# A change to a kernel

A Trainium2 kernel in Tile for eight cores. Each change is traced through the code before it is run; then its result is given, and at the end why.

## The inputs

From the reference program:

~~~python
D_MODEL = 1024
BATCH = 1
SEQ = 512
DEPTH = 4
N_MIXERS = 3
GRID_W = 64
D_FF = -(-8 * D_MODEL // (3 * 256)) * 256
NORM_EPS = 1e-6
NEG_INF = -1e30
QBLK = 128
A_GROUPS = ((128, 1), (512, 4), (2048, 16))
A_NG = len(A_GROUPS)
A_HEAD_DIM = 64
A_HEADS = D_MODEL // A_HEAD_DIM
A_QKV = 3 * A_NG * A_HEADS * A_HEAD_DIM
B_HEAD_DIM = 128
B_HEADS = D_MODEL // B_HEAD_DIM
B_KV_HEADS = 2
B_ROPE_THETA = 10000.0
B_QKV = (B_HEADS + 2 * B_KV_HEADS) * B_HEAD_DIM
C_HEADS = 16
C_Q_LORA = 384
C_KV_LORA = 256
C_NOPE = 64
C_ROPE = 32
C_V = 64
C_ROPE_THETA = 10000.0
C_IN = C_Q_LORA + C_KV_LORA + C_ROPE
N_A = (DEPTH + 2) // 3
N_B = (DEPTH + 1) // 3
N_C = DEPTH // 3
kernel_name = 'hybrid_dilated_axial_mla_encoder'
_drawn_inputs = setup_float32
def setup_float32(seed: int = 0) -> dict:
    key = jax.random.key(0)
    ks = jax.random.split(key, 20)
    f32 = jnp.float32
    def w(k, shape, fan_in):
        return jax.random.normal(k, shape, f32) * (fan_in ** -0.5)
    def g(k, shape):
        return 1.0 + 0.05 * jax.random.normal(k, shape, f32)
    return {
        'x': jax.random.normal(ks[0], (BATCH, SEQ, D_MODEL), f32),
        'norm_mix_pre': g(ks[1], (DEPTH, D_MODEL)),
        'norm_mix_post': g(ks[2], (DEPTH, D_MODEL)),
        'norm_ffn_pre': g(ks[3], (DEPTH, D_MODEL)),
        'norm_ffn_post': g(ks[4], (DEPTH, D_MODEL)),
        'ffn_wg': w(ks[5], (DEPTH, D_MODEL, D_FF), D_MODEL),
        'ffn_wu': w(ks[6], (DEPTH, D_MODEL, D_FF), D_MODEL),
        'ffn_wd': w(ks[7], (DEPTH, D_FF, D_MODEL), D_FF),
        'a_wqkv': w(ks[8], (N_A, D_MODEL, A_QKV), D_MODEL),
        'a_wo': w(ks[9], (N_A, A_HEADS * A_HEAD_DIM, D_MODEL), A_HEADS * A_HEAD_DIM),
        'b_wqkv': w(ks[10], (N_B, D_MODEL, B_QKV), D_MODEL),
        'b_qnorm': g(ks[11], (N_B, B_HEAD_DIM)),
        'b_knorm': g(ks[12], (N_B, B_HEAD_DIM)),
        'b_wo': w(ks[13], (N_B, B_HEADS * B_HEAD_DIM, D_MODEL), B_HEADS * B_HEAD_DIM),
        'c_win': w(ks[14], (N_C, D_MODEL, C_IN), D_MODEL),
        'c_qnorm': g(ks[15], (N_C, C_Q_LORA)),
        'c_kvnorm': g(ks[16], (N_C, C_KV_LORA)),
        'c_wuq': w(ks[17], (N_C, C_Q_LORA, C_HEADS * (C_NOPE + C_ROPE)), C_Q_LORA),
        'c_wukv': w(ks[18], (N_C, C_KV_LORA, C_HEADS * (C_NOPE + C_V)), C_KV_LORA),
        'c_wo': w(ks[19], (N_C, C_HEADS * C_V, D_MODEL), C_HEADS * C_V),
    }
def setup_float32(seed=0):
    import zlib
    import numpy as np
    out = dict(_drawn_inputs(seed))
    spreads = {}
    factors = {'b_knorm': 2.848, 'c_qnorm': 8.0}
    for name, (base, spread) in spreads.items():
        noise = np.random.default_rng([zlib.crc32(name.encode()), seed]).standard_normal(out[name].shape)
        drawn = base * np.exp(spread * noise) if base else spread * noise
        out[name] = __import__('jax').numpy.asarray(drawn.astype(out[name].dtype))
    for name, factor in factors.items():
        out[name] = (out[name] * factor).astype(out[name].dtype)
    return out
def setup_inputs():
    return {k: jnp.asarray(v).astype(jnp.bfloat16) for k, v in setup_float32(0).items()}
~~~

## The kernel

This version passes the check below. Parts that the changes do not touch are left out, as marked.

~~~python
import numpy as np
import ml_dtypes
import concourse.bass as bass
from concourse import mybir
BF = mybir.dt.bfloat16
H = mybir.dt.float16
F32 = mybir.dt.float32
I32 = mybir.dt.int32
ACT = mybir.ActivationFunctionType
ALU = mybir.AluOpType
AX = mybir.AxisListType
GROUPS = [list(range(8))]
EPS = 1e-6
DEPTH = 4
FF = 352
def input_shard_spec():
    ax = ("core_a", "core_b", "hbm")
    return {
        "x": (None, ax, None),
        "ffn_wg": (None, None, ax),
        "ffn_wu": (None, None, ax),
        "ffn_wd": (None, ax, None),
        "c_wuq": (None, None, ax),
        "c_wukv": (None, None, ax),
    }
def _bf(a):
    return np.ascontiguousarray(np.asarray(a, dtype=np.float32)).astype(ml_dtypes.bfloat16)
def _hf(a):
    return np.ascontiguousarray(np.asarray(a, dtype=np.float32)).astype(np.float16)
def _pos_tokens():
    p = np.arange(512)
    s, rr, R, i = p // 256, (p // 128) % 2, (p // 16) % 8, p % 16
    return 64 * R + 4 * i + 2 * s + rr
NEG = -60000.0
def _tables():
# ... lines 36 to 58 left out
    for a, pp in enumerate((pos // 64, pos % 64)):
        ang = pp[:, None] * fr[None, :]
        for pr in range(2):
            sli = slice(a * 64 + pr * 32, a * 64 + pr * 32 + 32)
            bc[:, sli] = np.cos(ang)
            bs[:, sli] = np.sin(ang) * (-1 if pr == 0 else 1)
    bc = bc.reshape(4, 128, 128).transpose(1, 0, 2)
    bs = bs.reshape(4, 128, 128).transpose(1, 0, 2)
# ... lines 67 to 77 left out
    return dict(dist=_bf(dist), slopes=slopes, bc=_hf(bc), bs=_hf(bs), cq=_hf(cq), ck=ck,
                ident=_bf(np.eye(128)), identh=_hf(np.eye(128)))
def kernel(tc, ins, outs):
    nc = tc.nc
    T = _tables()
    dr = {k: nc.inline_tensor(v, name="tab_" + k) for k, v in T.items()}
    pid = nc.sync.partition_id()
    with (
        tc.sbuf_pool(name="const", bufs=1) as cp,
        tc.sbuf_pool(name="wts", bufs=1) as wp,
        tc.sbuf_pool(name="work", bufs=2) as kp,
        tc.psum_pool(name="ps", bufs=2) as pp,
        tc.manual_schedule(engines={mybir.EngineType.PE, mybir.EngineType.Activation,
                                    mybir.EngineType.DVE, mybir.EngineType.SP}),
    ):
        V, S, PE = nc.vector, nc.scalar, nc.tensor
        def bank(name, shape=(128, 512), dt=F32, tag="t"):
            return pp.tile(list(shape), dt, name=name, tag=tag, bufs=2 if tag == "t" else 1)
        def bank2(name, shape=(128, 1024)):
            return pp.tile(list(shape), F32, name=name, tag="s", bufs=2)
        anchor = [None]
        def mm(*a, **k):
            anchor[0] = PE.matmul(*a, **k)
        queue, done, credit = [], set(), [0.0]
        clock, hold, events, tasks = [0.0], [0.0], {}, []
        def post(key, lat):
            events[key] = clock[0] + lat
        def spawn(gen, prio, lat=0.0):
            tasks.append([prio, clock[0] + lat, gen, None])
            tasks.sort(key=lambda x: x[0])
        def keep_warm(us):
            n = int(us * 0.85 / 0.135)
            if n > 0:
                ps = bank("warm", (128, 256))
                for _ in range(n):
                    PE.matmul(ps[:], ones[:], warm[:], start=True, stop=True)
        def drive():
            while tasks:
                best, soon = None, None
                for x in tasks:
                    if x[3] is not None:
                        if x[3] not in events:
                            continue
                        x[1], x[3] = max(x[1], events[x[3]]), None
                    if x[1] <= clock[0]:
                        best = x
                        break
                    soon = x[1] if soon is None else min(soon, x[1])
                if best is None:
                    if any(x[0] == 100 and x[3] is not None for x in tasks):
                        keep_warm(soon - clock[0])
                    clock[0] = soon
                    continue
                try:
                    y = next(best[2])
                except StopIteration:
                    tasks.remove(best)
                    continue
                if isinstance(y, str):
                    best[3] = y
                else:
                    clock[0] += y[0]
                    best[1] = clock[0] + y[1]
                    if best[0] == 100:
                        feed(sum(y))
        def run(entry):
            for d in entry[2]():
                if anchor[0] is not None:
                    tc.add_manual_dep(
                        d.ins, anchor[0].ins.name,
                        mybir.DependencyInfo(mybir.DependencyClass.Sync, mybir.DependencyReason.DATA),
                        reason="pace the loads")
        def feed(us):
            credit[0] = min(credit[0] + us * 0.9, 1.5)
            if clock[0] < hold[0]:
                return
            while queue and credit[0] > 0 and (queue[0][1] is None or queue[0][1] in done):
                e = queue.pop(0)
                credit[0] -= e[3]
                run(e)
        def need(key):
            while any(e[0] == key for e in queue):
                run(queue.pop(0))
        def later(key, after, cost, fn):
            queue.append((key, after, fn, cost))
        W, made = {}, {}
        def wtile(key, shape, tag, bufs=1, dt=BF):
            if key not in W:
                W[key] = wp.tile(list(shape), dt, name=key, tag=tag, bufs=bufs)
            return W[key]
        def q_aqkv(l, after=None):
            src = ins["a_wqkv"][l].rearrange("(f p) (c n) -> p f c n", p=128, n=1024)
            for k in (0, 3, 1, 4, 2, 5, 6, 7, 8):
                def fn(k=k):
                    t = wtile(f"aw{l}", [128, 9, 8, 128], "aw")
                    return [nc.sync.dma_start(out=t[:, k], in_=src[:, :, k, bass.ds(pid * 128, 128)])]
                later(f"aqkv{l}", after, 1.5, fn)
        def q_wo(l, src, after=None):
            v = src.rearrange("(f p) n -> p f n", p=128)
            for k in range(8):
                def fn(k=k):
                    t = wtile(f"wo{l}", [128, 8, 1024], "wo", 2)
                    return [nc.sync.dma_start(out=t[:, k, :], in_=v[:, k, :])]
                later(f"wo{l}", after, 0.8, fn)
        def q_ffn(l, after=None):
# ... lines 183 to 185 left out
                    def fn(k=k, hf=hf, v=v):
                        t = wtile(f"{k}{l}", [128, 8, FF], k, 2)
                        return [nc.sync.dma_start(out=t[:, 4 * hf:4 * hf + 4, :], in_=v[:, 4 * hf:4 * hf + 4, :])]
                    later(f"ffn{l}", after, 1.1, fn)
            for m in range(3):
                def fn(m=m):
                    M = 128 if m < 2 else 96
                    t = wtile(f"wd{l}", [128, 3, 1024], "wd", 2)
                    return [nc.sync.dma_start(out=t[0:M, m, :], in_=ins["ffn_wd"][l, m * 128:m * 128 + M])]
                later(f"ffn{l}", after, 0.8, fn)
        def q_const(key, shape, dt, srcs, cost=0.4, after=None):
            def fn():
                t = W[key] = cp.tile(list(shape), dt, name=key)
                return [nc.sync.dma_start(out=o(t), in_=i) for o, i in srcs]
            later(key, after, cost, fn)
        def full(t):
            return t[:]
        xin = kp.tile([64, 1024], BF, name="xin", tag="dsnd")
        nc.sync.dma_start(out=xin[:], in_=ins["x"][0])
        ident = cp.tile([128, 128], BF, name="ident")
        nc.scalar.dma_start(out=ident[:], in_=dr["ident"][:, :])
        S.preload_act_table_set("natural_log_exp_and_others")
        grows = cp.tile([128, 128], BF, name="grows")
# ... lines 209 to 211 left out
        ones = cp.tile([128, 128], BF, name="ones")
        V.memset(ones[:], 1.0)
        warm = cp.tile([128, 256], BF, name="warm")
        V.memset(warm[:], 1.0)
        epst = cp.tile([128, 1], F32, name="epst")
        V.memset(epst[:], EPS)
        onet = cp.tile([128, 1], F32, name="onet")
        V.memset(onet[:], 1.0)
        csnd = [cp.tile([128, 2, 16, 6], H, name=f"csnd{s}") for s in range(2)]
# ... lines 221 to 223 left out
        for _ in range(2):
            run(queue.pop(0))
        def load_dist():
            W["dist"] = kp.tile([128, 2304], BF, name="dist", tag="rc", bufs=1)
            return [nc.sync.dma_start(out=W["dist"][:], in_=dr["dist"][:, :])]
# ... lines 229 to 236 left out
            def fn(c=c, off=off):
                t = wtile("bcw", [128, 8, 1088], "aw")
                return [nc.sync.dma_start(out=t[:, :, 704 + c * 128:704 + (c + 1) * 128], in_=bsrc[:, :, bass.ds(off, 128)])]
# ... lines 240 to 249 left out
            def fn(k=k):
                t = W["bcw"]
                return [nc.sync.dma_start(out=t[:, 2 * k:2 * k + 2, 0:672], in_=wsrc[:, 2 * k:2 * k + 2, :])]
# ... lines 253 to 265 left out
        h_res = cp.tile([128, 2, 8, 32], F32, name="h_res")
        def coll(out, in_, stream=None, **kw):
            with tc.collective(replica_groups=GROUPS, shared_outs=[out], sems=1, stream=stream) as cc:
                inc = cc.remote_dma_broadcast_einops(out, in_, remote_sem=cc.sems[0], **kw)
                cc.wait_inc(cc.sems[0], inc, acquire=[out])
        def rsqrt(out, ms, n):
            S.activation(out, ms, ACT.Ln, bias=epst[0:out.shape[0], :], scale=1.0 / n)
            S.activation(out, out, ACT.Exp, scale=-0.5)
        def gain(a, l):
            return gains[:, a, l, :].unsqueeze(2).to_broadcast([128, 8, 32])
        def square(src, name):
            sq = kp.tile([128, 8, 32], BF, name=name + "sq", tag="sq")
            S.activation(sq[:], src, ACT.Square)
            return sq
        def mean_r(sq, ms, name):
            for f in range(8):
                mm(ms, ones[:], sq[:, f, :], start=(f == 0), stop=(f == 7))
            r = kp.tile([128, 32], F32, name=name + "r", tag="nr")
            rsqrt(r[:], ms, 1024)
            return r[:].unsqueeze(1).to_broadcast([128, 8, 32])
        def post_norm(ps, s, a, l, ms, name, out=None):
            sq = square(ps, name)
            yg = kp.tile([128, 8, 32], F32, name=name + "yg", tag="yg")
            V.tensor_tensor(yg[:], ps, gain(a, l), ALU.mult)
            yield 0.0, 0.5
            r = mean_r(sq, ms, name)
            V.tensor_tensor(yg[:], yg[:], r, ALU.mult)
            V.tensor_tensor(h_res[:, s] if out is None else out, yg[:], h_res[:, s], ALU.add)
            yield 0.25, 1.3
        def pre_norm(s, a, l, out, ms, name):
            sq = square(h_res[:, s], name)
            hg = kp.tile([128, 8, 32], F32, name=name + "hg", tag="hg")
            V.tensor_tensor(hg[:], h_res[:, s], gain(a, l), ALU.mult)
            hold[0] = max(hold[0], clock[0] + 3.0)
            yield 0.0, 0.5
            r = mean_r(sq, ms, name)
            return V.tensor_tensor(out, hg[:], r, ALU.mult)
        def send_y(s, a, l, yt, ms, name, key):
            snd = kp.tile([128, 2, 128], H, name=name + "snd", tag="snd")
            sent = yield from pre_norm(s, a, l, snd[:].rearrange("p a (i f) -> p f (a i)", f=8), ms, name)
            if key[0:2] == "y0":
                anchor[0] = sent
            coll(yt[:, 2 * s:2 * s + 2].rearrange("p a r i f -> p a r (i f)"), snd[:],
                 repeat="R p a c -> S p a R c", stream=f"s{s}")
            yield 0.25, 0.0
            post(key, 3.5)
            hold[0] = max(hold[0], clock[0] + 1.5)
        def new_yt(name):
            return kp.tile([128, 4, 8, 16, 8], H, name=name, tag="yt")
        def setcols(yt, s, f):
            return yt[:, 2 * s:2 * s + 2, :, :, f].rearrange("p a r i -> p (a r i)")
        def clscols(yt, r, f):
            return yt[:, r, :, :, f].rearrange("p r i -> p (r i)")
        hps = bank("hps")
        for f in range(8):
            mm(hps[:, f * 64:(f + 1) * 64], xin[:, f * 128:(f + 1) * 128],
               ident[0:64, 0:64].rearrange("p (i r) -> p r i", r=4), start=True, stop=True)
        hv = hps[:].rearrange("p (f s i) -> p s f i", f=8, s=2)
        for s in range(2):
            V.tensor_copy(h_res[:, s], hv[:, s])
        gps = bank("gps", (128, 128), BF)
        PE.transpose(gps[:], grows[:], ident[:])
        gains = cp.tile([128, 4, 4, 8], F32, name="gains")
        V.tensor_copy(gains[:], gps[:].rearrange("p (a l f) -> p a l f", a=4, l=4))
        yt = new_yt("yt0")
        for s in range(2):
            spawn(send_y(s, 0, 0, yt, bank(f"m0s{s}", tag="oc"[s])[:, 0:32], f"m0s{s}", f"y0{s}"), s)
        keep_warm(1.0)
        drive()
        keep_warm(3.5)
        def prep_bias():
            need("identh")
            bias = cp.tile([128, 2, 4, 768], H, name="bias")
            dist, slopes = W["dist"], W["slopes"]
            for h in range(2):
                c = h * 3
                V.tensor_scalar(bias[:, h, :, 0:512], dist[:, 0:2048].rearrange("p (r k) -> p r k", r=4),
                                slopes[:, c:c + 1], NEG, op0=ALU.mult, op1=ALU.max)
                for g in (1, 2):
                    V.tensor_scalar(bias[:, h, :, 384 + g * 128:512 + g * 128],
                                    dist[:, 1920 + g * 128:2048 + g * 128].unsqueeze(1).to_broadcast([128, 4, 128]),
                                    slopes[:, c + g:c + g + 1], NEG, op0=ALU.mult, op1=ALU.max)
            return bias
        def expo(src, Wd, scale, mx, nm):
            P = kp.tile([128, Wd], H, name="P" + nm, tag="P", bufs=3)
            sm = kp.tile([128, 2], F32, name="sm" + nm, tag="sm", bufs=4)
            S.activation(P[:], src, ACT.Exp, bias=mx, scale=scale, accum_out=sm[:, 0:1])
            return P, sm
        def soft_plain(sps, Wd, nm):
            mx = kp.tile([128, 1], F32, name="mx" + nm, tag="mx", bufs=4)
            V.tensor_reduce(mx[:], sps[:, 0:Wd], AX.X, ALU.max, negate=True)
            return expo(sps[:, 0:Wd], Wd, 1.0, mx[:], nm)
        def attention(l, nsub, score, soft, pv, nb, us):
            osnd = kp.tile([128, 2, 8, 32], H, name=f"osnd{l}", tag="osnd")
            orcv = kp.tile([128, 2, 8, 32], H, name=f"orcv{l}", tag="orcv")
            y2 = new_yt(f"y2{l}")
            made["y2"] = y2
            units = [(r, h) for r in range(4) for h in range(nsub)]
            n = len(units)
            P, sc, tps, PT, ops = {}, {}, {}, {}, {}
            def scores(k):
                r, h = units[k]
                sc[k] = bank2(f"s{l}{r}{h}")
                score(sc[k], r, h)
            scores(0)
            yield 0.3 * us, 0.0
            for k in range(n + 3):
                if k + 1 < n:
                    scores(k + 1)
                if k < n:
                    r, h = units[k]
                    P[k] = soft(sc.pop(k), r, h, f"{l}{r}{h}")
                    yield 0.25 * us, 0.0
                if 0 <= k - 3 < n:
                    r, h = units[k - 3]
                    s, rr = r // 2, r % 2
                    if rr == 0 and h == 0:
                        ops[s] = bank(f"o{l}{s}", (128, 2, 128), tag="o")
                    pv(ops[s], rr, r, h, PT.pop(k - 3))
                    if rr == 1 and h == nsub - 1:
                        S.copy(osnd[:, s].rearrange("p R (a i) -> p a R i", a=2),
                               ops[s][:].rearrange("p a (R i) -> p a R i", R=8))
                        coll(orcv[:, s], osnd[:, s], rearrange="R p S i -> S p R i", stream=f"s{s}")
                        hold[0] = max(hold[0], clock[0] + 1.5)
                        spawn(chain_o(l, s, orcv, y2), 2 * l, 2.4)
                    yield 0.25 * us, 0.0
                if 0 <= k - 2 < n:
                    PT[k - 2] = kp.tile([128, nb, 128], H, name=f"PT{l}{k}", tag="PT", bufs=3)
                    dst, src = PT[k - 2][:].rearrange("p b q -> p (b q)"), tps.pop(k - 2)
                    if k % 3 == 0 and k < n:
                        V.tensor_copy(dst, src[:])
                    else:
                        S.copy(dst, src[:])
                if 0 <= k - 1 < n:
                    p, sm = P.pop(k - 1)
                    V.reciprocal(sm[:, 1:2], sm[:, 0:1])
                    V.tensor_scalar(p[:], p[:], sm[:, 1:2], None, op0=ALU.mult)
                    tp = tps[k - 1] = bank(f"tp{l}{k}", (128, nb * 128), H)
                    for b in range(nb):
                        anchor[0] = PE.transpose(tp[:, b * 128:(b + 1) * 128], p[:, b * 128:(b + 1) * 128],
                                                 W["identh"][:])
                    yield 0.25 * us, 0.25 * us
        def chain_o(l, s, orcv, y2):
            yield f"c{4 * l + s - 1}"
            need(f"wo{l}")
            wo = W[f"wo{l}"]
            ps = bank(f"y{l}{s}", tag="c")
            yps = ps[:, 0:256].rearrange("p (f i) -> p f i", f=8)
            for f in range(8):
                for R in range(8):
                    mm(yps[:, f, :], wo[:, R, f * 128:(f + 1) * 128], orcv[:, s, R, :], start=(R == 0), stop=(R == 7))
                if f % 2 and f < 7:
                    yield 0.45, 0.0
            if s:
                done.add(f"wo{l}")
            yield from post_norm(yps, s, 1, l, ps[:, 256:288], f"pm{l}{s}")
            yield from send_y(s, 2, l, y2, ps[:, 288:320], f"f{l}{s}", f"f{l}{s}")
            post(f"c{4 * l + s}", 0.0)
        def chain_f(l, s, rc, yt):
            n = 4 * l + 2 + s
            yield f"c{n - 1}"
            ps = bank(f"rs{l}{s}", tag="c")
            for R in range(8):
                mm(ps[:, 0:256], W["identh"][:], rc[:, s, R, :], start=(R == 0), stop=(R == 7))
            fps = ps[:, 0:256].rearrange("p (f i) -> p f i", f=8)
            yield 1.1, 0.0
            if l == 3:
                yield from finish_out(s, fps, ps)
                return
            yield from post_norm(fps, s, 3, l, ps[:, 256:288], f"pf{l}{s}")
            if l == 1:
                yown = kp.tile([128, 8, 32], H, name="yown", tag="yown")
                yield from pre_norm(s, 0, 2, yown[:], ps[:, 288:320], f"m2s{s}")
                yield 0.25, 1.0
                yield from latents(s, yown, yt)
            else:
                yield from send_y(s, 0, l + 1, yt, ps[:, 288:320], f"m{l + 1}s{s}", f"y{l + 1}{s}")
            post(f"c{n}", 0.0)
        def finish_out(s, fps, ps):
            hb = kp.tile([128, 8, 32], BF, name="hb", tag="yown")
            yield from post_norm(fps, s, 3, 3, ps[:, 256:288], f"pf3{s}", out=hb[:])
            ops = bank(f"out{s}", (32, 1024), BF, tag="o")
            for f in range(8):
                PE.transpose(ops[:, f * 128:(f + 1) * 128], hb[:, f, :], ident[:])
            osb = kp.tile([32, 1024], BF, name="osb", tag="dsnd")
            S.copy(osb[:, 0:384], ops[:, 0:384])
            V.tensor_copy(osb[:, 384:1024], ops[:, 384:1024])
            oall = wp.tile([32, 8, 1024], BF, name=f"oall{s}", tag="wo", bufs=2)
            coll(oall[:], osb[:], repeat="R p f -> S p R f", stream=f"s{s}")
            dst = outs[0][0].rearrange("(R i s r) f -> s r i R f", R=8, i=16, s=2, r=2)
            for rr in range(2):
                nc.sync.dma_start(out=dst[s, rr], in_=oall[rr * 16:(rr + 1) * 16])
            post(f"c{14 + s}", 0.0)
            yield 0.3, 0.0
        def mixer_a(l, yt):
            need(f"aqkv{l // 3}")
            li = l // 3
            qT = [kp.tile([128, 512], H, name=f"qT{g}", tag=f"qT{g}", bufs=1) for g in range(3)]
            kT = [kp.tile([128, 512], H, name=f"kT{g}", tag=f"kT{g}", bufs=1) for g in range(3)]
            va = kp.tile([128, 4, 384], H, name="va", tag="va", bufs=1)
            aw = W[f"aw{li}"]
            for s in range(2):
                yield f"y{l}{s}"
                for g in range(3):
                    ps = bank2("qkps")
                    for c in range(2):
                        for f in range(8):
                            if f == 4:
                                yield 0.53, 0.0
                            mm(ps[:, c * 512:c * 512 + 256], aw[:, c * 3 + g, f, :], setcols(yt, s, f),
                               start=(f == 0), stop=(f == 7))
                        yield 0.53, 0.0
                    S.mul(qT[g][:, s * 256:(s + 1) * 256], ps[:, 0:256], 0.125)
                    V.tensor_copy(kT[g][:, s * 256:(s + 1) * 256], ps[:, 512:768])
                    if l == 0 and (s, g) == (1, 0):
                        made["bias"] = prep_bias()
                for rr in range(2):
                    r = 2 * s + rr
                    ps = bank("vps", (128, 384))
                    for f in range(8):
                        if f == 4:
                            yield 0.8, 0.0
                        mm(ps[:].rearrange("p (g n) -> p g n", g=3), clscols(yt, r, f), aw[:, 6:9, f, :],
                           start=(f == 0), stop=(f == 7))
                    if rr:
                        S.copy(va[:, r, :], ps[:])
                    else:
                        V.tensor_copy(va[:, r, :], ps[:])
                    yield 0.8, 0.0
            done.add(f"a{li}")
            bias = made["bias"]
            def score(sps, r, h):
                hs = slice(h * 64, h * 64 + 64)
                rs_ = slice(r * 128, (r + 1) * 128)
                mm(sps[:, 0:512], qT[0][hs, rs_], kT[0][hs, :], start=True, stop=True)
                for g in (1, 2):
                    mm(sps[:, 384 + g * 128:512 + g * 128], qT[g][hs, rs_], kT[g][hs, rs_], start=True, stop=True)
            def soft(sps, r, h, nm):
                mx = kp.tile([128, 1], F32, name="mx" + nm, tag="mx", bufs=4)
                sx = kp.tile([128, 768], F32, name="sx" + nm, tag="sx", bufs=2)
                V.tensor_tensor_reduce(sx[:], sps[:, 0:768], bias[:, h, r], -1.0, 3.0e38, ALU.add, ALU.min, mx[:])
                return expo(sx[:], 768, -1.0, mx[:], nm)
            def pv(ops, rr, r, h, PT):
                o = ops[h * 64:h * 64 + 64, rr, :]
                for b in range(6):
                    g, kb = (0, b) if b < 4 else (b - 3, r)
                    mm(o, va[:, kb, g * 128 + h * 64:g * 128 + h * 64 + 64], PT[:, b, :], start=(b == 0), stop=(b == 5))
            yield from attention(l, 2, score, soft, pv, 6, 1.45)
        def prep_b():
            need("bgain")
            bct, bst, bgain = W["bct"], W["bst"], W["bgain"]
            Ct = cp.tile([128, 4, 2, 128], H, name="Ct")
            St = cp.tile([128, 4, 2, 128], H, name="St")
            for c in range(2):
                V.tensor_tensor(Ct[:, :, c, :], bct[:], bgain[:, c, :].unsqueeze(1).to_broadcast([128, 4, 128]), ALU.mult)
                for pr in range(2):
                    sv = St[:, :, c, :].rearrange("p t (a r f) -> p t a r f", a=2, r=2)[:, :, :, pr, :]
                    bv = bst[:].rearrange("p t (a r f) -> p t a r f", a=2, r=2)[:, :, :, pr, :]
                    gv = bgain[:, c, :].rearrange("p (a r f) -> p a r f", a=2, r=2)[:, :, 1 - pr, :]
                    for a in range(2):
                        V.tensor_tensor(sv[:, :, a], bv[:, :, a], gv[:, a].unsqueeze(1).to_broadcast([128, 4, 32]), ALU.mult)
            return Ct, St
        def mixer_b(l, yt):
            Ct, St = made["b"]
            need("wb")
            wb = W["bcw"]
            qT = kp.tile([128, 512], H, name="bqT", tag="qT0", bufs=1)
            kT = kp.tile([128, 512], H, name="bkT", tag="kT0", bufs=1)
            v = kp.tile([128, 4, 128], H, name="bv", tag="v0", bufs=1)
            for s in range(2):
                yield f"y{l}{s}"
                ss = kp.tile([128, 2, 2], F32, name="bss", tag="bss")
                qr = kp.tile([128, 2, 256], H, name="bqr", tag="bqr")
                for a in range(2):
                    n = 2 * s + a
                    ps = bank2(f"bq{n}")
                    for f in range(8):
                        mm(ps[:, 0:384], clscols(yt, n, f), wb[:, f, 704:1088], start=(f == 0), stop=(f == 7))
                    yield 1.6, 0.0
                    junk = kp.tile([128, 128], BF, name="junk", tag="junk")
                    for c in range(2):
                        S.activation(junk[:], ps[:, c * 128:(c + 1) * 128], ACT.Square, accum_out=ss[:, a, c:c + 1])
                    S.copy(v[:, n, :], ps[:, 256:384])
                    t1 = kp.tile([128, 256], F32, name="bt1", tag="bt1")
                    t2 = kp.tile([128, 256], F32, name="bt2", tag="bt2")
                    V.tensor_tensor(t1[:], ps[:, 0:256], Ct[:, n].rearrange("p c d -> p (c d)"), ALU.mult)
                    pv_ = ps[:, 0:256].rearrange("p (a r f) -> p a r f", a=4, r=2)
                    sv = St[:, n].rearrange("p c (a r f) -> p (c a) r f", a=2, r=2)
                    tv = t2[:].rearrange("p (a r f) -> p a r f", a=4, r=2)
                    for pr in range(2):
                        V.tensor_tensor(tv[:, :, pr, :], pv_[:, :, 1 - pr, :], sv[:, :, pr, :], ALU.mult)
                    V.tensor_tensor(qr[:, a, :], t1[:], t2[:], ALU.add)
                ssf = ss[:].rearrange("p a c -> p (a c)")
                rsqrt(ssf, ssf, 128)
                yield 0.0, 1.8
                dg = kp.tile([128, 2, 2, 128], H, name="bdg", tag="bdg")
                tp = bank(f"bt{s}", (128, 2, 2, 128))
                for a in range(2):
                    for c in range(2):
                        V.tensor_scalar(dg[:, c, a, :], W["identh"][:], ss[:, a, c:c + 1], 128 ** -0.5 if c == 0 else 1.0,
                                        op0=ALU.mult, op1=ALU.mult)
                        mm(tp[:, c, a, :], qr[:, a, c * 128:(c + 1) * 128], dg[:, c, a, :], start=True, stop=True)
                S.copy(qT[:, s * 256:(s + 1) * 256], tp[:, 0].rearrange("p a q -> p (a q)"))
                S.copy(kT[:, s * 256:(s + 1) * 256], tp[:, 1].rearrange("p a q -> p (a q)"))
            def score(sps, r, h):
                mm(sps[:, 0:512], qT[:, r * 128:(r + 1) * 128], kT[:], start=True, stop=True)
            def pv(ops, rr, r, h, PT):
                for b in range(4):
                    mm(ops[:, rr, :], v[:, b, :], PT[:, b, :], start=(b == 0), stop=(b == 3))
            yield from attention(l, 1, score, lambda sps, r, h, nm: soft_plain(sps, 512, nm), pv, 4, 1.1)
        def prep_c():
            need("cqt")
            win, wuq, wukv, crows = W["bcw"], W["wuq"], W["wukv"], W["crows"]
            wrope = cp.tile([128, 3, 128], BF, name="wrope")
            wnope = cp.tile([128, 3, 128], BF, name="wnope")
            wkn = cp.tile([128, 2, 128], BF, name="wkn")
            V.tensor_copy(win[:, :, 672:688], win[:, :, 656:672])
            V.tensor_copy(win[:, :, 688:704], win[:, :, 640:656])
            for h in range(2):
# ... lines 585 to 588 left out
                V.tensor_copy(wrope[:, :, 64 + h * 32 + 16:64 + h * 32 + 32], wuq[:, :, h * 96 + 64:h * 96 + 80])
            cgps = bank("cgps", (128, 5), BF)
            PE.transpose(cgps[:], crows[:], ident[0:5, 0:5])
            cgain = cp.tile([128, 5], F32, name="cgain")
            V.tensor_copy(cgain[:], cgps[:])
            return wrope, wnope, wkn, cgain
        def latents(s, yown, lat):
            win, ckt, cgain = W["bcw"], W["ckt"], made["c"][3]
            ps = bank(f"cl{s}", tag="o")
            lp = ps[:, 0:192].rearrange("p (m i) -> p m i", m=6)
            for m in (5, 0, 1, 2, 3, 4):
                M = 128 if m < 5 else 64
                for f in range(8):
                    mm(lp[0:M, m, :], win[:, f, m * 128:m * 128 + M], yown[:, f, :], start=(f == 0), stop=(f == 7))
                if m % 2:
                    yield 0.45, 0.0
            out = csnd[s][:].rearrange("p a i f -> p f (a i)")
            k1 = kp.tile([32, 2, 32], F32, name="ck1", tag="ck1")
            V.tensor_tensor(k1[:, 0, :], lp[0:32, 5, :], ckt[0:32, s * 32:(s + 1) * 32], ALU.mult)
            V.tensor_tensor(k1[:, 1, :], lp[32:64, 5, :], ckt[32:64, s * 32:(s + 1) * 32], ALU.mult)
            V.tensor_tensor(out[0:32, 5, :], k1[:, 0, :], k1[:, 1, :], ALU.add)
            sq = kp.tile([128, 5, 32], BF, name="csq", tag="csq")
            S.activation(sq[:], lp[:, 0:5, :], ACT.Square)
            hold[0] = max(hold[0], clock[0] + 3.0)
            yield 0.0, 0.6
            r = kp.tile([128, 2, 32], F32, name="cr", tag="cr")
            for k, (a, b) in enumerate(((0, 3), (3, 5))):
                ms = ps[:, 192 + k * 32:224 + k * 32]
                for f in range(a, b):
                    mm(ms, ones[:], sq[:, f, :], start=(f == a), stop=(f == b - 1))
                S.activation(r[:, k, :], ms, ACT.Ln, bias=epst[:], scale=1.0 / (384 if k == 0 else 256))
            S.activation(r[:], r[:], ACT.Exp, scale=-0.5)
            lg = kp.tile([128, 5, 32], F32, name="clg", tag="clg")
            V.tensor_tensor(lg[:], lp[:, 0:5, :], cgain[:].unsqueeze(2).to_broadcast([128, 5, 32]), ALU.mult)
            for k, (a, b) in enumerate(((0, 3), (3, 5))):
                V.tensor_tensor(out[:, a:b, :], lg[:, a:b, :], r[:, k, :].unsqueeze(1).to_broadcast([128, b - a, 32]), ALU.mult)
            coll(lat[:, 2 * s:2 * s + 2].rearrange("p a r i f -> p a r (i f)"),
                 csnd[s][:].rearrange("p a i f -> p a (i f)"),
                 repeat="R p a c -> S p a R c", stream=f"s{s}")
            yield 0.3, 0.0
            post(f"y2{s}", 3.2)
            hold[0] = max(hold[0], clock[0] + 1.5)
            if s:
                done.add("c")
        def mixer_c(l, lat):
            wrope, wnope, wkn, cgain = made["c"]
            wukv, cqt = W["wukv"], W["cqt"]
            qh = [kp.tile([96, 512], H, name=f"cq{h}", tag=f"qT{h}", bufs=1) for h in range(2)]
            kh = [kp.tile([96, 512], H, name=f"ckk{h}", tag=f"kT{h}", bufs=1) for h in range(2)]
            v = kp.tile([128, 4, 128], H, name="cv", tag="v0", bufs=1)
            sc = 96 ** -0.5
            for s in range(2):
                yield f"y{l}{s}"
                ss = slice(s * 256, (s + 1) * 256)
                def lv(f):
                    return lat[:, 2 * s:2 * s + 2, :, :, f].rearrange("p a r i -> p (a r i)")
                p1 = bank2(f"cp1{s}")
                for f in range(3):
                    mm(p1[:, 0:256], wnope[:, f, :], lv(f), start=(f == 0), stop=(f == 2))
# ... lines 648 to 659 left out
                t1 = kp.tile([64, 2, 256], F32, name="cr1", tag="cr1", bufs=1)
# ... lines 661 to 668 left out
            def score(sps, r, h):
                mm(sps[:, 0:512], qh[h][:, r * 128:(r + 1) * 128], kh[h][:], start=True, stop=True)
            def pv(ops, rr, r, h, PT):
                for b in range(4):
                    mm(ops[h * 64:h * 64 + 64, rr, :], v[:, b, h * 64:h * 64 + 64], PT[:, b, :],
                       start=(b == 0), stop=(b == 3))
            yield from attention(l, 2, score, lambda sps, r, h, nm: soft_plain(sps, 512, nm), pv, 4, 1.2)
        def ffn_set(l, s, y2, rc, yt):
# ... lines 677 to 679 left out
            act = kp.tile([128, 3, 256], H, name=f"act{l}{s}", tag="act")
            prev = []
            def product():
                if prev:
                    m, M, sg = prev.pop()
                    V.tensor_tensor(act[0:M, m, :], sg[0:M, 0, :], sg[0:M, 1, :], ALU.mult)
            for m in range(3):
                M = 128 if m < 2 else 96
                gps, ups = bank(f"fg{l}{s}{m}", (128, 256)), bank2(f"fu{l}{s}{m}")
                g, e = (kp.tile([128, 256], F32, name=n, tag=n) for n in ("fg", "fe"))
                sg = kp.tile([128, 2, 256], H, name="fs", tag="fs")
# ... lines 691 to 706 left out
            dsnd = kp.tile([128, 8, 8, 32], H, name=f"dsnd{l}{s}", tag="dsnd")
            outs_ = {}
            def part(f, m):
                M = 128 if m < 2 else 96
                mm(outs_[f], wd[0:M, m, f * 128:(f + 1) * 128], act[0:M, m, :], start=(m == 0), stop=(m == 2))
            def evac(f, n, src, eng):
                o = dsnd[:, :, f:f + n, :].rearrange("p R f i -> p f R i")
                i_ = src.rearrange("p f (R i) -> p f R i", R=8)
                if eng:
                    V.tensor_copy(o, i_)
                else:
                    S.copy(o, i_)
# ... lines 719 to 753 left out
        def main():
            yt = made["yt"]
            for l in range(DEPTH):
                yield from (mixer_a if l in (0, 3) else mixer_b if l == 1 else mixer_c)(l, yt)
                y2 = made["y2"]
                rc = kp.tile([128, 2, 8, 256], H, name=f"rc{l}", tag="rc", bufs=1)
                if l == 1:
                    yt = kp.tile([128, 4, 8, 16, 6], H, name="lat", tag="yt")
# ... lines 762 to 775 left out
~~~

## The check

Each version is built for the chip and then run in the instruction-level simulator with its race detector on. The run must end, and the outputs must be finite and agree with the reference within bounds. A version can fail by a data race, a semaphore race, a deadlock, NaN or inf, wrong values, a read of memory that it has not written, or a refusal by the build. The simulator fills memory that was never written with NaN and refuses most reads of bytes that still belong to an earlier tile. Tile gives a tile its slot at its first write; tiles of one tag take their slots in the order in which the code first writes them, while other ready work may be reordered; a deadlock over slots is found when the kernel is built.

## Change 1, to the kernel above

~~~diff
--- before.py
+++ after.py
@@ -137,7 +137,10 @@
                     best[3] = y
                 else:
                     clock[0] += y[0]
-                    best[1] = clock[0] + y[1]
+                    lat = y[1]
+                    if best[0] < 100 and lat > 0 and not any(x[0] == 100 and x[3] is not None for x in tasks):
+                        lat = lat * 1.3 + 0.4
+                    best[1] = clock[0] + lat
                     if best[0] == 100:
                         feed(sum(y))
         def run(entry):
@@ -367,7 +370,12 @@
                 r, h = units[k]
                 sc[k] = bank2(f"s{l}{r}{h}")
                 score(sc[k], r, h)
+            ops[0] = bank(f"o{l}0", (128, 512), tag="o")
+            def spin(s, n):
+                for _ in range(n):
+                    PE.matmul(ops[s][:, 256:512], ones[:], warm[:], start=True, stop=True)
             scores(0)
+            spin(0, 6)
             yield 0.3 * us, 0.0
             for k in range(n + 3):
                 if k + 1 < n:
@@ -375,16 +383,18 @@
                 if k < n:
                     r, h = units[k]
                     P[k] = soft(sc.pop(k), r, h, f"{l}{r}{h}")
+                    if k < 3:
+                        spin(0, (8, 7, 4)[k])
                     yield 0.25 * us, 0.0
                 if 0 <= k - 3 < n:
                     r, h = units[k - 3]
                     s, rr = r // 2, r % 2
-                    if rr == 0 and h == 0:
-                        ops[s] = bank(f"o{l}{s}", (128, 2, 128), tag="o")
-                    pv(ops[s], rr, r, h, PT.pop(k - 3))
+                    if s and rr == 0 and h == 0:
+                        ops[s] = bank(f"o{l}{s}", (128, 512), tag="o")
+                    pv(ops[s][:, 0:256].rearrange("p (a q) -> p a q", a=2), rr, r, h, PT.pop(k - 3))
                     if rr == 1 and h == nsub - 1:
                         S.copy(osnd[:, s].rearrange("p R (a i) -> p a R i", a=2),
-                               ops[s][:].rearrange("p a (R i) -> p a R i", R=8))
+                               ops[s][:, 0:256].rearrange("p (a R i) -> p a R i", a=2, R=8))
                         coll(orcv[:, s], osnd[:, s], rearrange="R p S i -> S p R i", stream=f"s{s}")
                         hold[0] = max(hold[0], clock[0] + 1.5)
                         spawn(chain_o(l, s, orcv, y2), 2 * l, 2.4)
@@ -464,34 +474,44 @@
             kT = [kp.tile([128, 512], H, name=f"kT{g}", tag=f"kT{g}", bufs=1) for g in range(3)]
             va = kp.tile([128, 4, 384], H, name="va", tag="va", bufs=1)
             aw = W[f"aw{li}"]
-            for s in range(2):
-                yield f"y{l}{s}"
+            def qk(s, g):
+                ps = bank2("qkps")
+                for c in range(2):
+                    for f in range(8):
+                        mm(ps[:, c * 512:c * 512 + 256], aw[:, c * 3 + g, f, :], setcols(yt, s, f),
+                           start=(f == 0), stop=(f == 7))
+                        if f in (3, 7):
+                            yield 0.53, 0.0
+                S.mul(qT[g][:, s * 256:(s + 1) * 256], ps[:, 0:256], 0.125)
+                V.tensor_copy(kT[g][:, s * 256:(s + 1) * 256], ps[:, 512:768])
+            def vals(r, eng):
+                ps = bank("vps", (128, 384))
+                for f in range(8):
+                    if f == 4:
+                        yield 0.8, 0.0
+                    mm(ps[:].rearrange("p (g n) -> p g n", g=3), clscols(yt, r, f), aw[:, 6:9, f, :],
+                       start=(f == 0), stop=(f == 7))
+                if eng:
+                    S.copy(va[:, r, :], ps[:])
+                else:
+                    V.tensor_copy(va[:, r, :], ps[:])
+                yield 0.8, 0.0
+            if l == 0:
                 for g in range(3):
-                    ps = bank2("qkps")
-                    for c in range(2):
-                        for f in range(8):
-                            if f == 4:
-                                yield 0.53, 0.0
-                            mm(ps[:, c * 512:c * 512 + 256], aw[:, c * 3 + g, f, :], setcols(yt, s, f),
-                               start=(f == 0), stop=(f == 7))
-                        yield 0.53, 0.0
-                    S.mul(qT[g][:, s * 256:(s + 1) * 256], ps[:, 0:256], 0.125)
-                    V.tensor_copy(kT[g][:, s * 256:(s + 1) * 256], ps[:, 512:768])
-                    if l == 0 and (s, g) == (1, 0):
+                    for s in range(2):
+                        yield f"y{l}{s}"
+                        yield from qk(s, g)
+                for r in range(4):
+                    yield from vals(r, r > 0)
+                    if r == 1:
                         made["bias"] = prep_bias()
-                for rr in range(2):
-                    r = 2 * s + rr
-                    ps = bank("vps", (128, 384))
-                    for f in range(8):
-                        if f == 4:
-                            yield 0.8, 0.0
-                        mm(ps[:].rearrange("p (g n) -> p g n", g=3), clscols(yt, r, f), aw[:, 6:9, f, :],
-                           start=(f == 0), stop=(f == 7))
-                    if rr:
-                        S.copy(va[:, r, :], ps[:])
-                    else:
-                        V.tensor_copy(va[:, r, :], ps[:])
-                    yield 0.8, 0.0
+            else:
+                for s in range(2):
+                    yield f"y{l}{s}"
+                    for g in range(3):
+                        yield from qk(s, g)
+                    for rr in range(2):
+                        yield from vals(2 * s + rr, rr)
             done.add(f"a{li}")
             bias = made["bias"]
             def score(sps, r, h):
@@ -532,41 +552,50 @@
             qT = kp.tile([128, 512], H, name="bqT", tag="qT0", bufs=1)
             kT = kp.tile([128, 512], H, name="bkT", tag="kT0", bufs=1)
             v = kp.tile([128, 4, 128], H, name="bv", tag="v0", bufs=1)
-            for s in range(2):
-                yield f"y{l}{s}"
-                ss = kp.tile([128, 2, 2], F32, name="bss", tag="bss")
-                qr = kp.tile([128, 2, 256], H, name="bqr", tag="bqr")
-                for a in range(2):
-                    n = 2 * s + a
-                    ps = bank2(f"bq{n}")
-                    for f in range(8):
-                        mm(ps[:, 0:384], clscols(yt, n, f), wb[:, f, 704:1088], start=(f == 0), stop=(f == 7))
-                    yield 1.6, 0.0
-                    junk = kp.tile([128, 128], BF, name="junk", tag="junk")
-                    for c in range(2):
-                        S.activation(junk[:], ps[:, c * 128:(c + 1) * 128], ACT.Square, accum_out=ss[:, a, c:c + 1])
-                    S.copy(v[:, n, :], ps[:, 256:384])
-                    t1 = kp.tile([128, 256], F32, name="bt1", tag="bt1")
-                    t2 = kp.tile([128, 256], F32, name="bt2", tag="bt2")
-                    V.tensor_tensor(t1[:], ps[:, 0:256], Ct[:, n].rearrange("p c d -> p (c d)"), ALU.mult)
-                    pv_ = ps[:, 0:256].rearrange("p (a r f) -> p a r f", a=4, r=2)
-                    sv = St[:, n].rearrange("p c (a r f) -> p (c a) r f", a=2, r=2)
-                    tv = t2[:].rearrange("p (a r f) -> p a r f", a=4, r=2)
-                    for pr in range(2):
-                        V.tensor_tensor(tv[:, :, pr, :], pv_[:, :, 1 - pr, :], sv[:, :, pr, :], ALU.mult)
-                    V.tensor_tensor(qr[:, a, :], t1[:], t2[:], ALU.add)
-                ssf = ss[:].rearrange("p a c -> p (a c)")
-                rsqrt(ssf, ssf, 128)
-                yield 0.0, 1.8
-                dg = kp.tile([128, 2, 2, 128], H, name="bdg", tag="bdg")
-                tp = bank(f"bt{s}", (128, 2, 2, 128))
-                for a in range(2):
-                    for c in range(2):
-                        V.tensor_scalar(dg[:, c, a, :], W["identh"][:], ss[:, a, c:c + 1], 128 ** -0.5 if c == 0 else 1.0,
-                                        op0=ALU.mult, op1=ALU.mult)
-                        mm(tp[:, c, a, :], qr[:, a, c * 128:(c + 1) * 128], dg[:, c, a, :], start=True, stop=True)
-                S.copy(qT[:, s * 256:(s + 1) * 256], tp[:, 0].rearrange("p a q -> p (a q)"))
-                S.copy(kT[:, s * 256:(s + 1) * 256], tp[:, 1].rearrange("p a q -> p (a q)"))
+            def tile_in(n):
+                ps = bank2(f"bq{n}")
+                for f in range(8):
+                    mm(ps[:, 0:384], clscols(yt, n, f), wb[:, f, 704:1088], start=(f == 0), stop=(f == 7))
+                    if f == 3:
+                        yield 0.8, 0.0
+                junk = kp.tile([128, 128], BF, name="junk", tag="junk")
+                ss = kp.tile([128, 2], F32, name="bss", tag="bss")
+                qr = kp.tile([128, 256], H, name="bqr", tag="bqr")
+                for c in range(2):
+                    S.activation(junk[:], ps[:, c * 128:(c + 1) * 128], ACT.Square, accum_out=ss[:, c:c + 1])
+                rsqrt(ss[:], ss[:], 128)
+                t1 = kp.tile([128, 256], F32, name="bt1", tag="bt1")
+                t2 = kp.tile([128, 256], F32, name="bt2", tag="bt2")
+                V.tensor_tensor(t1[:], ps[:, 0:256], Ct[:, n].rearrange("p c d -> p (c d)"), ALU.mult)
+                pv_ = ps[:, 0:256].rearrange("p (a r f) -> p a r f", a=4, r=2)
+                sv = St[:, n].rearrange("p c (a r f) -> p (c a) r f", a=2, r=2)
+                tv = t2[:].rearrange("p (a r f) -> p a r f", a=4, r=2)
+                for pr in range(2):
+                    V.tensor_tensor(tv[:, :, pr, :], pv_[:, :, 1 - pr, :], sv[:, :, pr, :], ALU.mult)
+                V.tensor_tensor(qr[:], t1[:], t2[:], ALU.add)
+                S.copy(v[:, n, :], ps[:, 256:384])
+                yield 0.8, 0.0
+                pend.append((n, ss, qr))
+            def finish():
+                n, ss, qr = pend.pop(0)
+                dg = kp.tile([128, 2, 128], H, name="bdg", tag="bdg")
+                tp = bank(f"bt{n}", (128, 2, 128))
+                for c in range(2):
+                    V.tensor_scalar(dg[:, c, :], W["identh"][:], ss[:, c:c + 1], 128 ** -0.5 if c == 0 else 1.0,
+                                    op0=ALU.mult, op1=ALU.mult)
+                    mm(tp[:, c, :], qr[:, c * 128:(c + 1) * 128], dg[:, c, :], start=True, stop=True)
+                S.copy(qT[:, n * 128:(n + 1) * 128], tp[:, 0, :])
+                S.copy(kT[:, n * 128:(n + 1) * 128], tp[:, 1, :])
+            pend = []
+            for n in range(4):
+                if n % 2 == 0:
+                    yield f"y{l}{n // 2}"
+                yield from tile_in(n)
+                if n != 1:
+                    while len(pend) > 1:
+                        finish()
+            yield 0.0, 1.2
+            finish()
             def score(sps, r, h):
                 mm(sps[:, 0:512], qT[:, r * 128:(r + 1) * 128], kT[:], start=True, stop=True)
             def pv(ops, rr, r, h, PT):
~~~

### Trace

1. Diff inventory.
 - `drive`: non-main latencies become `lat * 1.3 + 0.4` while main is not waiting on an event. No buffer is touched; the order in which generators emit instructions may change.
 - `attention`: `ops[0]` is made early as `(128, 512)` F32, tag "o". `spin` writes columns 256:512 from `ones` and `warm`. `pv` and the `osnd` copy take columns 0:256.
 - `mixer_a`: split into `qk` and `vals`. For l == 0 the loop is g outside s, then four `vals`; `prep_bias` moves after r == 1.
 - `mixer_b`: per-tile `tile_in(n)` and `finish()` with a list `pend`. `bss` becomes `[128, 2]`, `bqr` `[128, 256]`, `bdg` `[128, 2, 128]`, and `bt{n}` `(128, 2, 128)`.

2. `drive`. `lat` is a new local, assigned from `y[1]` before use. `y` is a tuple in this branch, because the string case is taken first. Can the stretched latency break the order between chains? `chain_o` opens with `yield f"c{4 * l + s - 1}"`, `chain_f` with `yield f"c{n - 1}"`, and each ends in a `post`, so the hand-over is by event, not by clock. Only the interleaving with main moves.

3. `spin` and PSUM bits. `ops[s][:, 256:512]` is 256 fp32 columns, bytes 1024 to 2047 of one 2 KiB bank. The stationary operand `ones` is 128 by 128 and the moving operand `warm` is 128 by 256, both bf16 and both memset early. Each spin matmul has `start=True`, and the Trainium skill's PSUM page says that such a matmul clears the written bits of the whole bank over the quadrants written. Does a spin fall inside an open `pv` group? Spins are issued before the loop (6) and at k = 0, 1, 2 (8, 7, 4). The first `pv` needs `0 <= k - 3`, hence k = 3. The matmuls start and finish in program order on TensorE, so no spin follows the first `pv` into `ops[0]`. `ops[1]` gets none.

4. The slot of tag "o", one buffer. Earlier holders when a spin first writes:
 - layer 0: `m0s0`, last read by the `rsqrt` that feeds `y00`, emitted before attention;
 - layer 1: `o01`, already copied into `osnd`;
 - layer 2: `cl1` from `latents`, which posts `y21` at its end, and `mixer_c` yields on that key before attention;
 - layer 3: `o21`.
 `ops[1]` is made at the first s = 1 unit, after the `S.copy` of `ops[0]` was emitted in an earlier trip. No holder waits for a later instruction.

5. Shapes there. `ops[s][:, 0:256].rearrange("p (a q) -> p a q", a=2)` is [128, 2, 128], which `ops[h * 64:h * 64 + 64, rr, :]` indexes. The copy's input `"p (a R i) -> p a R i"` with a = 2, R = 8 gives i = 16, which matches `osnd[:, s]` split as a = 2, i = 16. All 256 columns are written by rr = 0 and 1, on 128 partitions either by two h halves or by one full output.

6. `mixer_a`, l == 0. `yield f"y{l}{s}"` now occurs three times per key; `drive` tests `x[3] not in events` and never deletes a key, so the repeats resume. `qk` writes `qT[g]` and `kT[g]` for all six (g, s), and `vals` writes `va[:, r, :]` for r = 0..3. `qkps` uses bank 0 for c = 0 and bank 1 for c = 1, with `S.mul` and `V.tensor_copy` on separate banks as they read. `prep_bias` still comes before `bias = made["bias"]`, and its `need("identh")` makes sure that the loads have been issued. Those loads depend on `anchor[0]`, a matmul already emitted, so no cycle arises. The l == 3 branch keeps the old order with the same `rr` engine choice.

7. `mixer_b`: tags and lifetimes. `ss` (tag "bss"), `qr` (tag "bqr"), `t1` and `t2` come from `kp`, opened as `tc.sbuf_pool(name="work", bufs=2)`, with no `bufs=` of their own. Two slots each. Who reads them last? `ss` is read by `V.tensor_scalar(dg[:, c, :], W["identh"][:], ss[:, c:c + 1], ...)` and `qr` by `mm(tp[:, c, :], qr[...], dg[:, c, :])`, both in `finish()`.

8. The loop by hand.
 - n = 0: `tile_in(0)` takes bss slot 0 and bqr slot 0; `pend` = [0]. n != 1, but the length is 1, so no `finish`.
 - n = 1: `tile_in(1)` takes slot 1 of both; `pend` = [0, 1]. `if n != 1` is false, so no `finish` although the length is 2.
 - n = 2: after `y11`, `tile_in(2)` is emitted in full. It writes a third `ss` and a third `qr`, with both slots of both tags still waiting for readers not yet emitted. Only then does `while len(pend) > 1` emit `finish` for 0 and for 1.
 Three tiles are therefore alive in two slots.

9. Is there still an order that frees a slot in time? The kernel runs under `tc.manual_schedule` with PE, Activation and DVE named, so those engines take the order of the code. On VectorE, `V.tensor_tensor(qr[:], t1[:], t2[:], ALU.add)` of n = 2 needs the bqr slot of tile 0. That slot is released by the matmuls of `finish(0)`, which read `dg`, written by the `V.tensor_scalar` of `finish(0)`. That instruction stands behind the blocked add on the same queue, which the Trainium skill's TensorE page describes as strict FIFO. The add waits for the matmul, the matmul waits for `dg`, and `dg` waits behind the add.

10. The same closure exists through ScalarE. The `ACT.Square` with `accum_out=ss[:, c:c + 1]` of n = 2 waits for bss slot 0, whose release needs the `V.tensor_scalar` of `finish(0)`, itself behind the blocked add. Could one `finish` before n = 2 have been emitted elsewhere? `finish` is called only in the `n != 1` branch and after the loop, so no. The removed code held one `ss` and one `qr` per s, with the consumers in the same trip, so two slots sufficed there.

11. Rest of `mixer_b`. `bt{n}` is 256 fp32 columns, within one bank of tag "t", and `S.copy` drains it directly. `ss` is an F32 scalar operand, and `qr` and `dg` are both fp16. `qT` and `kT` columns `n * 128` cover 512. The closure name `pend` is bound before the first call. These lines would give the same arithmetic if they ran.

12. Weighing. Steps 2 to 6 close. Steps 8 to 10 give a cycle over the two slots of "bqr" and "bss" in layer 1, fixed by the order of the code and independent of timing. The only doubt is whether the builder may hoist `finish(0)` over the add despite `manual_schedule`. The forecast is a deadlock over slots, expected to be found at build.

Verdict before the run: it deadlocks (chance of passing: 7 in 100).

### Result

The version deadlocked.

~~~text
concourse.bass_interp.DeadlockException: Deadlock detected!
Tile bss_1383 (needed by I-1385, InstActivation from kernel.py::565) is waiting for a slot of tag 'bss' (without tag= or offset=, a tile's tag is its name) of pool 'work' (bufs=2); all of that tag's slots are held by bss_1271, bss_1309.
If the tiles on a line above must be live at the same time, raise bufs= for their tag or give some of them another tag.
Core 0, ins I-1386, InstActivation from kernel.py::565 deadlocked waiting for instruction I-1385, InstActivation from kernel.py::565 to complete in instruction I-1386
Core 0, ins I-1387, InstActivation from kernel.py::275 deadlocked waiting for instruction I-1386, InstActivation from kernel.py::565 to complete in instruction I-1387
Core 0, ins I-1387, InstActivation from kernel.py::275 deadlocked waiting for instruction I-1385, InstActivation from kernel.py::565 to complete in instruction I-1387
Core 0, ins I-1388, InstActivation from kernel.py::276 deadlocked waiting for instruction I-1387, InstActivation from kernel.py::275 to complete in instruction I-1388
Core 0, ins I-1388, InstActivation from kernel.py::276 deadlocked waiting for instruction I-1386, InstActivation from kernel.py::565 to complete in instruction I-1388
Core 0, ins I-1388, InstActivation from kernel.py::276 deadlocked waiting for instruction I-1385, InstActivation from kernel.py::565 to complete in instruction I-1388
Core 0, ins I-1391, InstTensorTensor from kernel.py::569 deadlocked waiting for instruction I-1385, InstActivation from kernel.py::565 to complete in instruction I-1391
Core 0, ins I-1391, InstTensorTensor from kernel.py::569 deadlocked waiting for instruction I-1386, InstActivation from kernel.py::565 to complete in instruction I-1391
Core 0, ins I-1392, InstTensorTensor from kernel.py::574 deadlocked waiting for instruction I-1385, InstActivation from kernel.py::565 to complete in instruction I-1392
Core 0, ins I-1392, InstTensorTensor from kernels/tile_own_b035c
~~~

## Trying a fix

Steps 8 to 10 found this: bss_1383, needed by I-1385, is tile 2's statistic, while bss_1271 and bss_1309 are those of tiles 0 and 1. "bqr" has the same three lifetimes behind the cut message. Both tags need a third slot; an earlier `finish` would undo the deferral.

~~~diff
--- before.py
+++ after.py
@@ -560,6 +560,6 @@
                         yield 0.8, 0.0
                 junk = kp.tile([128, 128], BF, name="junk", tag="junk")
-                ss = kp.tile([128, 2], F32, name="bss", tag="bss")
-                qr = kp.tile([128, 256], H, name="bqr", tag="bqr")
+                ss = kp.tile([128, 2], F32, name="bss", tag="bss", bufs=3)
+                qr = kp.tile([128, 256], H, name="bqr", tag="bqr", bufs=3)
                 for c in range(2):
                     S.activation(junk[:], ps[:, c * 128:(c + 1) * 128], ACT.Square, accum_out=ss[:, c:c + 1])
~~~

Tile 2 takes third slots, and tile 3 reuses those of tile 0, whose readers in `finish(0)` are already emitted. The qr data takes 3 * 512 = 1536 bytes per partition against 2048 before change 1, and "bdg" shrank too, so space should hold. A fault in the spins, the new order of `mixer_a` or the stretched latencies could still lie behind the first one, but the trace of those parts closes. Chance of passing: 88 in 100.

The patched version passed the check.

The run confirms that three slots per tag suffice, though not on a chip, where the patched version was not run. It does not show that "bqr" needs its third slot, as neither line ran alone. The patch cures the fault and keeps the whole change, for one more slot per tag. "an earlier `finish` would undo the deferral" is too broad: dropping `if n != 1` would undo it only around tile 1, and is another place to mend.

## Why change 1 failed

The rule, that a third live tile of a two-slot tag must wait for a release, is in the message. That the release lies behind the wait comes from the code: `tc.manual_schedule` keeps `finish()` for tile 0 after all of `tile_in(2)`. Before the change the readers of `ss` and `qr` came in the same trip of the loop over `s`, ahead of the next first write.

On a chip. The build stops while the instructions are being ordered, so no program exists and nothing reaches a chip.

The trace in hindsight. The forecast before the first run was right. Step 8 decided it: three tiles alive in two slots, since `finish` is skipped at n = 1.

Steps 9 and 10 found both tags. The message names bss, step 10's path, and shows VectorE stopping already at I-1391, ahead of the add into `qr` that step 9 took as the blocked instruction. A shortage of bqr alone was not run.

Step 2 has one false phrase, "Only the interleaving with main moves". The stretched latency also moves `clock[0]`, from which `hold[0]` is set, and `feed` compares the two before it issues loads.

Step 6's `need("identh")` rests on queue entries whose lines are left out.

The first result settles step 12's doubt: `finish(0)` was not hoisted. The patched version has neither the bss nor the bqr shortage, and its pass shows that no second fault in the rest of change 1 was hidden from the check.

To carry over. When a loop is software-pipelined so that a tile's last reader is emitted in a later trip, go through the code in emission order, skipped trips included. At each first write of a tile, count that tile and the earlier tiles of its tag whose last reader is not yet emitted. A count above the tag's `bufs` means that the write waits for a reader emitted later. Where the engines keep the order of the code and that reader stands behind the waiting write, on its queue or through a dependency, the kernel deadlocks.
